# A change to a kernel

A Trainium2 kernel in raw Bass. Each change is traced through the code before it is run; then its result is given, and at the end why.

## The inputs

From the reference program:

~~~python
D_MODEL = 1024
BATCH = 1
SEQ = 256
DEPTH = 2
N_MEM = 256
RMS_EPS = 1e-6
MAX_POS_OFFSET = 1024
MASK_VALUE = -1e30
SSM_GROUPS = 32
SSM_GROUP_CH = 16
SSM_WIDTH = SSM_GROUPS * SSM_GROUP_CH
SSM_STATE = 64
MLA_HEADS = 8
MLA_Q_RANK = 512
MLA_KV_RANK = 256
MLA_NOPE = 64
MLA_ROPE = 32
MLA_V = 64
MLA_WIDTH = MLA_HEADS * MLA_V
ROPE_THETA = 10000.0
Q_BLOCK = 128
HG_HEADS = 4
HG_DK = 128
HG_DV = 128
HG_WIDTH = HG_HEADS * HG_DK
HG_CHUNK = 64
X_HEADS = 4
X_HEAD_DIM = 128
X_WIDTH = X_HEADS * X_HEAD_DIM
D_FF = -(-(8 * D_MODEL) // (3 * 256)) * 256
N_BRANCH = 3
IN_SPLITS = [SSM_WIDTH, MLA_Q_RANK, MLA_KV_RANK, MLA_ROPE,
             HG_HEADS * HG_DK, HG_HEADS * HG_DK, HG_HEADS * HG_DV, HG_HEADS * HG_DV,
             N_BRANCH * D_MODEL]
D_IN = sum(IN_SPLITS)
HEAD_DIM = 64
SWA_Q_HEADS = 8
SWA_KV_HEADS = 2
WINDOW = 128
BLOCK = 128
DIFF_HEADS = 4
DIFF_QK_DIM = 64
DIFF_V_DIM = 2 * DIFF_QK_DIM
D_FF_2 = ((8 * D_MODEL // 3 + 127) // 128) * 128
EPS = 1e-6
def setup_inputs(seed=0):
    out = dict(first_inputs(seed))
    for name, value in second_inputs(seed + 1).items():
        if name != "x":
            out[name + "_2"] = value
    return out
def setup_inputs(seed=0):
    import zlib
    import numpy as np
    out = dict(_drawn_inputs(seed))
    spreads = {}
    factors = {'ssm_lam_re': 8.0,
     'ssm_lam_im': 2.754,
     'ssm_b_re': 3.882,
     'ssm_b_im': 3.739,
     'ssm_c_re': 3.892,
     'ssm_c_im': 3.839,
     'ssm_log_step': 2.934,
     'mla_q_norm': 6.066,
     'norm_cross': 5.526,
     'norm_mem': 2.714,
     'qn_a_2': 8.0,
     'kn_a_2': 8.0,
     'sink_2': 8.0,
     'qn_b_2': 5.236,
     'kn_b_2': 5.571,
     'lk2_2': 3.676,
     'subln_2': 3.592,
     'g_ffn_2': 3.082,
     'conv_b_2': 4.446}
    for name, (base, spread) in spreads.items():
        noise = np.random.default_rng([zlib.crc32(name.encode()), seed]).standard_normal(out[name].shape)
        drawn = base * np.exp(spread * noise) if base else spread * noise
        out[name] = __import__('jax').numpy.asarray(drawn.astype(out[name].dtype))
    for name, factor in factors.items():
        out[name] = (out[name] * factor).astype(out[name].dtype)
    return out
~~~

## The kernel

This version passes the check below. Parts that the changes do not touch are left out, as marked.

~~~python
# ... lines 1 to 3 stand in the diff
from concourse import mybir
ALU = mybir.AluOpType
ACT = mybir.ActivationFunctionType
F32 = mybir.dt.float32
F32R = mybir.dt.float32r
I32 = mybir.dt.int32
U8 = mybir.dt.uint8
AX_X = mybir.AxisListType.X
P = 128
S = 256
TT = S // P
DM = 1024
KT = DM // P
DEPTH = 2
# ... lines 18 to 24 left out
QD = NOPE + ROPE
# ... lines 26 to 28 left out
FT = DFF // P
# ... lines 30 to 32 left out
SWQ, SWKV, DFH = 8, 2, 4
HD = 64
QK_UNITS = [[(0, 8, 0)], [(512, 2, 1), (768, 4, 2)], [(1024, 4, 2), (1280, 4, 3)], [(1536, 4, 3)]]
NU = len(QK_UNITS)
RSLOTS = 4
# ... lines 38 to 40 left out
BANKS = 8
def build(nc, T, out):
# ... lines 43 to 55 stand in the diff
        HG = sb("HG", [P, TT, 512])
        UT = sb("UT", [P, 4, S])
        OT = sb("OT", [P, 8, S])
        PB = sb("PB", [P, 2048])
        W = sb("W", [P, RSLOTS, WCOLS])
        WH = sb("WH", [P, HSLOTS, WCOLS], F32R)
        WL = sb("WL", [P, HSLOTS, WCOLS], F32R)
        IDENT = sb("IDENT", [P, P])
        MASK = sb("MASK", [P, TT, S])
# ... lines 65 to 83 left out
        SINK = sb("SINK", [P, DEPTH, SWQ])
        LAM = sb("LAM", [P, DEPTH, 4])
        SST = sb("SST", [P, 14, 32])
        BT = sb("BT", [P, 4, 2, P])
# ... lines 88 to 96 stand in the diff
        banks = [ctx.enter_context(nc.psum_tensor(f"bank{i}", [P, 512], F32)) for i in range(BANKS)]
        class Sems:
# ... lines 99 to 104 left out
        sem = Sems()
# ... lines 106 to 136 left out
        proj2 = A[:, 0:4608].rearrange("p (t n) -> p t n", t=TT)
        qkT = TB[:, 0:15 * S].rearrange("p (k t) -> p k t", t=S)
# ... lines 139 to 144 stand in the diff
                    for v in (PB[:, 0:512], PB[:, 512:1024], M[:, c:c + 512], M[:, c + 512:c + 1024])]
                   for c in (0, 2048)]
# ... lines 147 to 154 left out
        NR1 = n
        NR2 = 4 * FT
# ... lines 157 to 162 stand in the diff
        R1 = M[:, 0:128]
        R2 = [M[:, 128:256], M[:, 256:384]]
# ... lines 165 to 173 left out
        group = {}
# ... lines 175 to 178 left out
        split_before = {}
# ... lines 180 to 183 left out
        def ahead(name):
            upto = split_before[name]
            while (upto < len(splits) and upto < split_before[name] + AHEAD
                   and splits[upto][0] < chunk_before[name] + RSLOTS):
                upto += 1
            return upto
        def wait_full(eng, name, split_to=None):
# ... lines 191 to 194 left out
        def bank(name):
            return banks[group[name][0]]
        def wait_freed(eng, name):
            b, n = group[name]
            eng.wait_ge(sem[f"bank_free{b}"], n)
        all_maps = [(tag, l, h) for l in range(DEPTH) for tag, n in (("mla", HEADS), ("cross", XH)) for h in range(n)]
        all_maps += [("a2", l, i) for l in range(DEPTH) for i in range(SWQ + 2 * DFH)]
        map_at = {m: n + 1 for n, m in enumerate(all_maps)}
        with_probs = [m for m in all_maps if m[0] != "a2" or m[2] < SWQ or m[2] % 2 == 1]
        probs_at = {m: n + 1 for n, m in enumerate(with_probs)}
        FINAL = 4 * DEPTH
        xn_at = lambda n: n + 1 if n < FINAL else n
        def p_buf(tag, i):
            return Pm2[i % 4] if tag == "a2" else Pm[i % 4]
        def t_buf(tag, i):
            return PT[(i // 2) % 2] if tag == "a2" and i >= SWQ else PT[i % 2]
# ... lines 211 to 214 left out
        def low_done(m):
            who = splits[m][1]
            return f"low_{who}", sum(1 for _, w in splits[:m + 1] if w == who)
# ... lines 218 to 228 stand in the diff
                    pe.wait_ge(sem[f"bank_free{b}"], use - 1)
                return banks[b]
# ... lines 231 to 236 stand in the diff
            def chunk(name, srcs, k, cols, low="dve"):
# ... lines 238 to 263 left out
            def product(out, a, b, at_a, at_b, start, stop):
                if not isinstance(a, (list, tuple)):
                    return pe.matmul(out, at_a(a), at_b(b), start=start, stop=stop, skip_group_check=True)
                for i, (x, y) in enumerate(((0, 0), (0, 1), (1, 0))):
# ... lines 268 to 274 stand in the diff
                    need_rows(act, k0 + kstep)
# ... lines 276 to 282 left out
                    if k0 + kstep == K:
# ... lines 284 to 289 stand in the diff
            def wide_steps(tag, wname, l, act, K, low="dve"):
# ... lines 291 to 359 left out
            fresh = []
# ... lines 361 to 367 stand in the diff
                ps = begin(tag, "s", m)
                for tt in range(TT):
                    ins = pe.matmul(ps[:, tt * S:tt * S + S], qT[:, tt * P:tt * P + P], kT,
                                    start=(tt == 0), stop=(tt == TT - 1), skip_group_check=True)
                end(ins, tag, "s", m)
            def probs_T(tag, m):
                ps = begin(tag, "t", m)
                for kt in range(TT):
                    for tt in range(TT):
                        ins = pe.transpose(ps[:, kt * S + tt * P:kt * S + tt * P + P],
                                           p_buf(tag, m[1])[:, tt, kt * P:kt * P + P], IDENT[:, :])
                end(ins, tag, "t", m)
# ... lines 380 to 443 left out
            def to_T(tag, src, tiles, wait=None):
# ... lines 445 to 453 left out
            for l in range(DEPTH):
# ... lines 455 to 535 left out
                to_T(("hoT", l), lambda tt, h: HV[:, tt, h * P:h * P + P], 4, wait=(sem["ho_ready"], 2 * (l + 1)))
# ... lines 537 to 554 left out
                for h in range(HEADS + 3):
# ... lines 556 to 559 left out
                    if 2 <= h < HEADS + 2:
                        pe.wait_ge(sem["probs"], probs_at["mla", l, h - 2])
# ... lines 562 to 567 left out
                to_T(("mg", l), lambda tt, k: merged[:, tt, k * P:k * P + P], KT, wait=(sem["merged"], 4 * (l + 1)))
# ... lines 569 to 578 left out
                for h in range(XH + 3):
                    if h < XH:
                        scores("cross", (l, h), cqT[:, h, :], ckT[:, h, :])
                    if 2 <= h < XH + 2:
                        pe.wait_ge(sem["probs"], probs_at["cross", l, h - 2])
# ... lines 584 to 643 left out
            for l in range(DEPTH):
# ... lines 645 to 650 left out
                def qk_T(unit, js):
                    pe.wait_ge(sem["roped2"], NU * l + unit + 1)
                    for j in js:
                        ps = begin("qk2", l, j)
                        for k in range(2):
# ... lines 656 to 729 stand in the diff
                input_from("hT", nrm)
# ... lines 731 to 735 left out
        def low_parts(eng, who, done, upto):
            for m in range(done[0], min(upto, len(splits))):
                n, low = splits[m]
# ... lines 739 to 748 left out
        def _(sp):
            sp.dma_start(X[:, :, :], T["x"][0].rearrange("(t p) n -> p t n", p=P)).then_inc(sem["x_rows"], 16)
            def param(dst, src, **how):
                sp.dma_start(dst, src, **how).then_inc(sem["params"], 16)
# ... lines 753 to 760 left out
            def later(dst, src, **how):
                sp.dma_start(dst, src, **how).then_inc(sem["params_later"], 16)
# ... lines 763 to 786 left out
            for n, (name, srcs, k, cols) in enumerate(chunks):
# ... lines 788 to 799 left out
                for i, src in enumerate(srcs):
                    sp.dma_start(dst[:, :, i * part:(i + 1) * part], src).then_inc(sem[f"w_full{n % RSLOTS}"], 16)
            for tt in range(TT):
                for h in range(2):
                    wait_freed(sp, ("f2d", DEPTH - 1, tt, h))
# ... lines 805 to 807 left out
        def _(pool):
            count = [0]
            def link(ins):
                count[0] += 1
                ins.then_inc(sem["pool_chain"], 1)
                pool.wait_ge(sem["pool_chain"], count[0])
            def signal(ins, name, value):
                ins.then_inc(sem[name], 1)
                pool.wait_ge(sem[name], value)
# ... lines 817 to 851 left out
            def split_to(m):
                low_parts(pool, "pool", lows, m)
# ... lines 854 to 887 left out
            wait_full(pool, ("co", DEPTH - 1, XH - 1))
# ... lines 889 to 895 left out
            signal(pool.affine_select(out=MASK[:, :, :], in_=MASK[:, :, :], compare_op=ALU.is_ge, fill=NEG,
                                    base=128, pattern=[[-P, TT], [1, S]], channel_multiplier=-1), "band", 1)
# ... lines 898 to 907 stand in the diff
                    signal(pool.tensor_tensor(v, v, NHALF[:, 0:2], ALU.pow), "yb_rstd", DFH * l + g + 1)
# ... lines 909 to 912 left out
        def _(act):
            count = [0]
            def link(ins):
                count[0] += 1
                ins.then_inc(sem["act_chain"], 1)
                act.wait_ge(sem["act_chain"], count[0])
            def signal(ins, name, value):
                ins.then_inc(sem[name], 1)
                act.wait_ge(sem[name], value)
            def free_after(ins, *name):
                b, n = group[name]
                ins.then_inc(sem[f"bank_free{b}"], 1)
                act.wait_ge(sem[f"bank_free{b}"], n)
# ... lines 926 to 941 left out
            def full(*name):
                wait_full(act, name, split_to)
# ... lines 944 to 949 left out
            def sums_of(n, version):
                split_to(split_before[(*version, TT - 1, 1)])
                for tt in range(TT):
                    for h in range(2):
                        cols = slice(h * 512, h * 512 + 512)
# ... lines 955 to 957 left out
            def norm_rows(n, src, dst=XN):
                split_to(ahead(("hT", n, 0)) - 1)
# ... lines 960 to 965 stand in the diff
                        full("hT", n, k // 2)
                    signal(copy(HTH[:, k, :], bank(("hT", n, k // 2))[:, (k % 2) * S:(k % 2) * S + S],
                                gain(name, l, k, KT)), "ht_high", next_ht())
            def evict(dst, *name, width=512, func=ACT.Copy, scale=1.0):
                full(*name)
                free_after(act.activation(dst, bank(name)[:, 0:width], func, scale=scale), *name)
# ... lines 972 to 980 stand in the diff
                        link(ins)
                    p = p_buf(tag, i)[:, tt, :]
                    ins = act.activation(p, p, ACT.Exp, bias=NMX[:, i % 4, tt:tt + 1], accum_out=SUM[:, i % 4, tt:tt + 1])
                signal(ins, "exps", map_at[tag, *m])
            def aff_high(tag, l):
                for k in range(FT):
# ... lines 987 to 990 left out
                    else:
                        act.wait_ge(*down_used(tag, l, k - KT))
# ... lines 993 to 995 left out
            def high_of(k, n, *name):
                split_to(max(split_before[name], ahead(name) - 1))
                wait_full(act, name)
                highs_done[0] += 1
                signal(copy(HTH[:, k:k + n, :].rearrange("p a b -> p (a b)"), bank(name)[:, 0:n * S]),
                       "in_high", highs_done[0])
            def take_PT(tag, m, i):
                evict(t_buf(tag, i).rearrange("p a b -> p (a b)"), tag, "t", m)
# ... lines 1004 to 1032 left out
            def setup_rest():
                act.wait_ge(sem["setup_dve"], 2 * DEPTH)
# ... lines 1035 to 1042 left out
            for l in range(DEPTH):
# ... lines 1044 to 1192 left out
                    signal(act.activation(aff[:, f, :], bank(("ff", l, f))[:, 0:S], ACT.Silu),
                           "ffn_gate", FT * l + f + 1)
# ... lines 1195 to 1200 stand in the diff
                else:
                    for tt in range(TT):
                        act.wait_ge(sem["x_final"], tt + 1)
                        ins = act.activation(XN[:, tt, :], X[:, tt, :], ACT.Square, accum_out=SSQ[:, nrm, tt:tt + 1])
                    signal(ins, "ssq", nrm + 1)
# ... lines 1206 to 1212 stand in the diff
                            full("p2", l, j, tt)
                            if NU * l + j >= 2:
                                act.wait_ge(sem["qk_ssq"], NU * l + j - 1)
                            n = 64 * sum(u[1] for u in QK_UNITS[j]) if j == NU - 1 else 512
# ... lines 1217 to 1245 stand in the diff
                nrm += 1
                def conv_silu(f):
                    act.wait_ge(sem["conv_taps"], FT * l + f + 1)
                    signal(act.activation(aff[:, f, :], aff[:, f, :], ACT.Silu), "conv_silu", FT * l + f + 1)
                for f in range(FT):
                    full("f2", l, f)
                    wcol = lambda j: PAR[:, C2 + l * NR2 + j * FT + f:C2 + l * NR2 + j * FT + f + 1]
                    signal(act.activation(aff[:, f, :], bank(("f2", l, f))[:, 0:S], ACT.Identity, scale=wcol(1),
                                          bias=wcol(3)), "conv_mid", FT * l + f + 1)
# ... lines 1255 to 1259 left out
        def _(dve):
            count = [0]
            def link(ins):
                count[0] += 1
                ins.then_inc(sem["dve_chain"], 1)
                dve.wait_ge(sem["dve_chain"], count[0])
            def signal(ins, name, value):
                ins.then_inc(sem[name], 1)
                dve.wait_ge(sem[name], value)
            def free_after(ins, *name):
                b, n = group[name]
                ins.then_inc(sem[f"bank_free{b}"], 1)
                dve.wait_ge(sem[f"bank_free{b}"], n)
            lows = [0]
            def split_to(upto):
                low_parts(dve, "dve", lows, upto)
            def full(*name):
                wait_full(dve, name, split_to)
            tt_ = dve.tensor_tensor
            ts_ = dve.tensor_scalar
            stt = dve.scalar_tensor_tensor
            ht_count = [0]
            def norm_rows(n, src, dst=XN):
# ... lines 1283 to 1288 stand in the diff
                        ht_count[0] += 2
# ... lines 1290 to 1300 left out
            def low_of(k, n, *name):
                lows_done[0] += 1
                part = lambda t: t[:, k:k + n, :].rearrange("p a b -> p (a b)")
                split_to(max(split_before[name], ahead(name) - 1))
                dve.wait_ge(sem["in_high"], lows_done[0])
                free_after(tt_(part(HTL), bank(name)[:, 0:n * S], part(HTH).bitcast(F32), ALU.subtract), *name)
# ... lines 1307 to 1319 left out
                link(tt_(t, t, shape_tmp, ALU.subtract))
# ... lines 1321 to 1326 stand in the diff
                p = p_buf(tag, i)
# ... lines 1328 to 1331 left out
                nm = NMX[:, i % 4, :]
                if sink is None:
                    signal(dve.tensor_reduce(nm, p, AX_X, ALU.max, negate=True), "row_max", map_at[tag, *m])
# ... lines 1335 to 1337 left out
            def normalize(tag, m, i):
                dve.wait_ge(sem["exps"], map_at[tag, *m])
                link(dve.reciprocal(SUM[:, i % 4, :], SUM[:, i % 4, :]))
                for tt in range(TT):
                    ins = ts_(p_buf(tag, i)[:, tt, :], p_buf(tag, i)[:, tt, :], SUM[:, i % 4, tt:tt + 1], None, ALU.mult)
                    if tt == 0:
                        link(ins)
                signal(ins, "probs", probs_at[tag, *m])
# ... lines 1346 to 1673 left out
            dve.wait_ge(sem["band"], 1)
# ... lines 1675 to 1680 stand in the diff
                nrm += 1
                for c, (trig, half) in enumerate(((0, 0), (0, 1), (1, 0), (1, 1))):
                    for kind in range(4):
# ... lines 1684 to 1690 stand in the diff
                    signal(dve.tensor_reduce(ssq.rearrange("p (t h) -> p t h", t=TT),
                                             sq2[u % 2][:, :, 0:nh * HD].rearrange("p t (h d) -> p t h d", d=HD),
# ... lines 1693 to 1698 stand in the diff
                        v = proj2[:, :, c0:c0 + n * HD].rearrange("p t (h d) -> p t h d", d=HD)
                        h0 = (c0 - 512 * u) // HD
# ... lines 1701 to 1706 stand in the diff
                                          .broadcast_to([P, TT, n, 32]) for c in range(4)]
# ... lines 1708 to 1716 left out
                        if n == 2:
# ... lines 1718 to 1762 stand in the diff
                nrm += 1
# ... lines 1764 to 1792 left out
~~~

## The check

Each version is built for the chip and then run in the instruction-level simulator with its race detector on. The run must end, and the outputs must be finite and agree with the reference within bounds. A version can fail by a data race, a semaphore race, a deadlock, NaN or inf, wrong values, a read of memory that it has not written, or a refusal by the build. The simulator fills memory that was never written with NaN and refuses most reads of bytes that still belong to an earlier tile.

## Change 1, to the kernel above

~~~diff
--- before.py
+++ after.py
@@ -1,3 +1,4 @@
+import itertools
 from contextlib import ExitStack
 import numpy as np
 import concourse.bass as bass
@@ -43,13 +44,16 @@
     with ExitStack() as ctx:
         def sb(name, shape, dt=F32):
             return ctx.enter_context(nc.sbuf_tensor(name, shape, dt))
+        m_at, _ = nc.bump_sbuf(5760 * 4)
         X = sb("X", [P, TT, DM])
         XN = sb("XN", [P, TT, DM])
         HTH = sb("HTH", [P, KT, S], F32R)
         HTL = sb("HTL", [P, KT, S], F32R)
         A = sb("A", [P, 6144])
         TB = sb("TB", [P, 8192])
-        M = sb("M", [P, 5760])
+        M = nc.alloc_sbuf_tensor_at("M", [P, 5760], F32, offset=m_at)
+        BANDR = nc.alloc_sbuf_tensor_at("BANDR", [P, TT, P], F32R, offset=m_at + 5120 * 4)
+        IDENTR = nc.alloc_sbuf_tensor_at("IDENTR", [P, P], F32R, offset=m_at + (5120 + TT * P) * 4)
         HQ = sb("HQ", [P, HGH, S])
         HK = sb("HK", [P, HGH, S])
         HV = sb("HV", [P, TT, 512])
@@ -88,9 +92,10 @@
         CT = sb("CT", [P, 2, PAIRS, 32])
         QKG = BT[:, 0:2, :, :].rearrange("p a b n -> p (a b n)").rearrange("p (l c d) -> p l c d", l=DEPTH, c=4)
         SUBLN = BT[:, 2, :, :]
-        NMX = sb("NMX", [P, 4, TT])
-        SUM = sb("SUM", [P, 4, TT])
-        SINKE = sb("SINKE", [P, 4, TT])
+        NMX = sb("NMX", [P, 16, TT])
+        SUM = sb("SUM", [P, 16, TT])
+        SINKE = sb("SINKE", [P, SWQ, TT])
+        NSINK = sb("NSINK", [P, DEPTH, SWQ])
         SMALL = sb("SMALL", [P, 64])
         SCR = sb("SCR", [P, 256])
         YSSQ = sb("YSSQ", [P, DFH, TT])
@@ -139,6 +144,8 @@
         sq2 = [TB[:, 4096 + 1024 * i:5120 + 1024 * i].rearrange("p (t n) -> p t n", t=TT) for i in range(2)]
         ro2 = [TB[:, 6144 + 512 * i:6656 + 512 * i].rearrange("p (t h d) -> p t h d", t=TT, d=32) for i in range(2)]
         GR = TB[:, 7168:8192].rearrange("p (c k t d) -> p c k t d", c=4, k=4, t=TT)
+        HT2 = M[:, 3072:5120].rearrange("p (k t) -> p k t", t=S)
+        yat = proj2[:, :, 0:512]
         kdup = M[:, 0:512].rearrange("p (t h d) -> p t h d", t=TT, d=P)
         ybt = M[:, 512:1536].rearrange("p (t n) -> p t n", t=TT)
         Pm, Pm2 = [[v.rearrange("p (t s) -> p t s", t=TT)
@@ -157,6 +164,7 @@
         C2 = NR1
         C3 = C2 + DEPTH * NR2
         CLS = C3 + 4 * PAIRS
+        whole = {"g_attn_2": HT2}
         def gain(name, l, k, per):
             c = at_row[name] + l * per + k
             return PAR[:, c:c + 1]
@@ -218,11 +226,16 @@
         @block.tensor
         def _(pe):
             done = {"n": 0}
+            uses = {}
+            unfinished = set()
             open_at = {}
             def begin(*name):
-                n = done["n"]
+                while done["n"] % BANKS in unfinished:
+                    done["n"] += 1
+                b = done["n"] % BANKS
                 done["n"] += 1
-                b, use = n % BANKS, n // BANKS + 1
+                use = uses[b] = uses.get(b, 0) + 1
+                unfinished.add(b)
                 assert name not in group, name
                 group[name] = (b, use)
                 if use > 1:
@@ -231,6 +244,7 @@
             def end(ins, *name):
                 split_before[name] = len(splits)
                 chunk_before[name] = len(chunks)
+                unfinished.discard(group[name][0])
                 ins.then_inc(sem[f"bank_full{group[name][0]}"], 1)
             def freed(*name):
                 wait_freed(pe, name)
@@ -268,7 +282,10 @@
                     m = pe.matmul(out, at_a(a[x]), at_b(b[y]), start=(start and i == 0), stop=(stop and i == 2),
                                   skip_group_check=True)
                 return m
-            def token_out(tag, wname, l, act, K, c0, cols, low="dve", kstep=2):
+            def token_out(*args, **how):
+                for _ in token_steps(*args, **how):
+                    pass
+            def token_steps(tag, wname, l, act, K, c0, cols, low="dve", kstep=2):
                 ps = [begin(*tag, tt) for tt in range(TT)]
                 for k0 in range(0, K, kstep):
                     n, w = chunk(tag, rows(wname, l, k0, kstep, c0, cols), kstep, cols, low)
@@ -284,6 +301,7 @@
                         release_with(n, (*tag, TT - 1))
                     else:
                         release(n, m)
+                    yield
             def token_out_wide(*args, **how):
                 for _ in wide_steps(*args, **how):
                     pass
@@ -361,7 +379,7 @@
             def input_from(*tag, per=2, tiles=KT):
                 fresh[:] = [((*tag, j), per * j) for j in range(tiles // per)]
             def need_rows(act, k):
-                while act is HT and fresh and k > fresh[0][1]:
+                while any(act is t for t in (HT, *whole.values())) and fresh and k > fresh[0][1]:
                     freed(*fresh.pop(0)[0])
             HT = (HTH, HTL)
             def scores(tag, m, qT, kT):
@@ -656,74 +674,120 @@
                             for tt in range(TT):
                                 m = pe.transpose(ps[:, k * S + tt * P:k * S + tt * P + P], srcs[2 * j + k](tt), IDENT[:, :])
                         end(m, "qk2", l, j)
-                for j in range(5):
-                    token_out(("p2", l, j), "w_in_2", l, HT, KT, 512 * j, 512 if j < 4 else 256, low="pool")
-                    if j == 2:
+                def proj(j, kstep=2):
+                    return token_steps(("p2", l, j), "w_in_2", l, HT2, KT, 512 * j, 512 if j < 4 else 256, low=None,
+                                       kstep=kstep)
+                def window_scores(h):
+                    r = 64 * (h % 2)
+                    ps = begin("a2", "s", (l, h))
+                    for tt in range(TT):
+                        pe.matmul(ps[:, tt * S:tt * S + S], qkT[r:r + 64, h // 2, tt * P:tt * P + P],
+                                  qkT[r:r + 64, 4 + h // 4, :], start=(tt == 0), stop=False, skip_group_check=True)
+                    for tt in range(TT):
+                        c = tt * S + (1 - tt) * P
+                        m = pe.matmul(ps[:, c:c + P], IDENTR[:, :], BANDR[:, tt, :], start=False, stop=(tt == TT - 1),
+                                      skip_group_check=True)
+                    end(m, "a2", "s", (l, h))
+                def window_probs(h):
+                    freed("a2", "s", (l, h))
+                    probs_T("a2", (l, h))
+                def window_out(h):
+                    freed("a2", "t", (l, h))
+                    for tt in range(TT):
+                        if h == 0:
+                            begin("so", l, tt)
+                        ps = bank(("so", l, tt))
+                        for kt in range(TT):
+                            m = pe.matmul(ps[:, h * HD:h * HD + HD], t_buf("a2", h)[:, kt, tt * P:tt * P + P],
+                                          proj2[:, kt, 640 + (h // 4) * HD:640 + (h // 4) * HD + HD],
+                                          start=(h == 0 and kt == 0), stop=(h == SWQ - 1 and kt == TT - 1),
+                                          skip_group_check=True)
+                        if h == SWQ - 1:
+                            end(m, "so", l, tt)
+                def diff_scores(h):
+                    r = 64 * (h % 2)
+                    scores("a2", (l, SWQ + h), qkT[r:r + 64, 6 + h // 2, :], qkT[r:r + 64, 10 + h // 2, :])
+                def diff_probs(g):
+                    i = SWQ + 2 * g + 1
+                    pe.wait_ge(sem["probs"], probs_at["a2", l, i])
+                    probs_T("a2", (l, i))
+                def diff_out(g):
+                    i = SWQ + 2 * g + 1
+                    pt = t_buf("a2", i)
+                    freed("a2", "t", (l, i))
+                    ps = begin("do", l, g)
+                    for tt in range(TT):
+                        for kt in range(TT):
+                            m = pe.matmul(ps[:, tt * P:tt * P + P], pt[:, kt, tt * P:tt * P + P],
+                                          proj2[:, kt, 1792 + g * P:1792 + g * P + P],
+                                          start=(tt == 0 and kt == 0), stop=(tt == 1 and kt == 1),
+                                          skip_group_check=True)
+                    end(m, "do", l, g)
+                def out_T(tag, src, j):
+                    ps = begin(tag, l, j)
+                    for k in range(2):
+                        for tt in range(TT):
+                            m = pe.transpose(ps[:, k * S + tt * P:k * S + tt * P + P],
+                                             src[:, tt, (2 * j + k) * P:(2 * j + k) * P + P], IDENT[:, :])
+                    end(m, tag, l, j)
+                for j in range(3):
+                    for _ in proj(j):
+                        pass
+                    if j == 1:
                         qk_T(0, (0, 1))
-                    if j == 3:
-                        qk_T(1, (2, 3))
-                maps = [("sw", h) for h in range(SWQ)] + [("df", h) for h in range(2 * DFH)]
-                for i in range(len(maps) + 3):
-                    if i == 0:
-                        for j in range(3):
-                            freed("qk2", l, j)
-                    if i == 2:
-                        qk_T(2, (4, 5))
-                    if i == 4:
-                        qk_T(3, (6,))
-                    if i == SWQ:
-                        for j in range(3, 7):
-                            freed("qk2", l, j)
-                    if i < len(maps):
-                        kind, h = maps[i]
-                        r = 64 * (h % 2)
-                        if kind == "sw":
-                            scores("a2", (l, i), qkT[r:r + 64, h // 2, :], qkT[r:r + 64, 4 + h // 4, :])
-                        else:
-                            scores("a2", (l, i), qkT[r:r + 64, 6 + h // 2, :], qkT[r:r + 64, 10 + h // 2, :])
-                    if 2 <= i < len(maps) + 2:
-                        kind, h = maps[i - 2]
-                        if kind == "sw" or h % 2 == 1:
-                            pe.wait_ge(sem["probs"], probs_at["a2", l, i - 2])
-                            probs_T("a2", (l, i - 2))
-                    if i >= 3:
-                        kind, h = maps[i - 3]
-                        pt = t_buf("a2", i - 3)
-                        if kind == "sw":
-                            freed("a2", "t", (l, i - 3))
-                            if h % 2 == 0:
-                                begin("so", l, h // 2)
-                            ps = bank(("so", l, h // 2))
-                            for kt in range(TT):
-                                m = pe.matmul(ps[64 * (h % 2):64 * (h % 2) + 64, 0:S],
-                                              proj2[:, kt, 640 + (h // 4) * HD:640 + (h // 4) * HD + HD],
-                                              pt[:, kt, :], start=(kt == 0), stop=(kt == 1), skip_group_check=True)
-                            if h % 2 == 1:
-                                end(m, "so", l, h // 2)
-                        elif h % 2 == 1:
-                            freed("a2", "t", (l, i - 3))
-                            g = h // 2
-                            ps = begin("do", l, g)
-                            for tt in range(TT):
-                                for kt in range(TT):
-                                    m = pe.matmul(ps[:, tt * P:tt * P + P], pt[:, kt, tt * P:tt * P + P],
-                                                  proj2[:, kt, 1792 + g * P:1792 + g * P + P],
-                                                  start=(tt == 0 and kt == 0), stop=(tt == 1 and kt == 1),
-                                                  skip_group_check=True)
-                            end(m, "do", l, g)
-                    if i == len(maps):
-                        for g in range(SWQ // 2):
-                            freed("so", l, g)
-                        mix = wide_steps(("wo2", l), "w_out_2", l, HT, 8, low="pool")
-                        next(mix)
-                        next(mix)
-                    if i > len(maps):
-                        next(mix)
+                qk_T(1, (2, 3))
+                for j in range(3):
+                    freed("qk2", l, j)
+                pe.wait_ge(sem["band_high"], 1)
+                rest = itertools.chain(proj(3), proj(4, kstep=4))
+                for h in range(SWQ):
+                    window_scores(h)
+                    next(rest, None)
+                    if h >= 1:
+                        window_probs(h - 1)
+                    if h >= 2:
+                        window_out(h - 2)
+                qk_T(2, (4, 5))
+                window_probs(SWQ - 1)
+                window_out(SWQ - 2)
+                qk_T(3, (6,))
+                for j in range(3, 7):
+                    freed("qk2", l, j)
+                diff_scores(0)
+                diff_scores(1)
+                for tt in range(TT):
+                    freed("p2", l, 4, tt)
+                window_out(SWQ - 1)
+                diff_scores(2)
+                diff_scores(3)
+                for tt in range(TT):
+                    freed("so", l, tt)
+                for j in range(2):
+                    out_T("yaT", yat, j)
+                diff_probs(0)
+                mix = wide_steps(("wo2", l), "w_out_2", l, HT, 8, low="pool")
                 for g in range(DFH):
-                    freed("do", l, g)
-                to_T(("ybT", l), lambda tt, k: ybt[:, tt, k * P:k * P + P], 4)
-                for j in range(2):
-                    freed("ybT", l, j)
+                    if g < 2:
+                        diff_scores(2 * g + 4)
+                        diff_scores(2 * g + 5)
+                    if g == 0:
+                        for j in range(2):
+                            freed("yaT", l, j)
+                    next(mix)
+                    if g == DFH - 1:
+                        for i in range(2):
+                            freed("do", l, i)
+                        out_T("ybT", ybt, 0)
+                    diff_out(g)
+                    if g < DFH - 1:
+                        diff_probs(g + 1)
+                freed("ybT", l, 0)
+                next(mix)
+                next(mix)
+                for i in range(2, DFH):
+                    freed("do", l, i)
+                out_T("ybT", ybt, 1)
+                freed("ybT", l, 1)
                 for _ in mix:
                     pass
                 norm_T(nrm)
@@ -898,10 +962,8 @@
             for l in range(DEPTH):
                 norm_rstd(nrm, halves=l > 0)
                 nrm += 1
-                split_to(ahead(("p2", l, 4, 1)))
                 for g in range(DFH):
-                    if g == DFH - 1:
-                        split_to(split_before["do", l, g] + 1)
+                    split_to(ahead(("do", l, g)))
                     pool.wait_ge(sem["yb_sq"], DFH * l + g + 1)
                     v = YSSQ[:, g, :]
                     link(pool.tensor_scalar(v, v, 1.0 / P, EPS, ALU.mult, ALU.add))
@@ -960,6 +1022,15 @@
                 act.wait_ge(sem["rstd"], n + 1)
                 signal(copy(dst[:, 0, :], src[:, 0, :], RSTD[:, n, 0:1]), "xn_act", xn_at(n))
             def norm_cols(n, name, l):
+                if name in whole:
+                    dst = whole[name]
+                    split_to(ahead(("hT", n, 0)))
+                    for j in range(0, KT // 2, 2):
+                        full("hT", n, j)
+                        ps = bank(("hT", n, j))
+                        link(copy(dst[:, 2 * j, :], ps[:, 0:S], gain(name, l, 2 * j, KT)))
+                        free_after(copy(dst[:, 2 * j + 1, :], ps[:, S:2 * S], gain(name, l, 2 * j + 1, KT)), "hT", n, j)
+                    return
                 split_to(ahead(("hT", n, 0)))
                 for k in range(KT):
                     if k % 2 == 0:
@@ -972,9 +1043,17 @@
             two = lambda buf, j: buf[:, 2 * j:2 * j + 2, :].rearrange("p a b -> p (a b)")
             def exps(tag, m, i):
                 act.wait_ge(sem["row_max"], map_at[tag, *m])
-                if tag == "a2" and i < SWQ:
-                    signal(act.activation(SINKE[:, i % 4, :], NMX[:, i % 4, :], ACT.Exp, bias=SINK[:, m[0], i:i + 1]),
-                           "sink_exp", SWQ * m[0] + i + 1)
+                if tag == "a2":
+                    if i < SWQ:
+                        link(act.activation(SINKE[:, i, :], NMX[:, i, :], ACT.Exp, bias=SINK[:, m[0], i:i + 1]))
+                    ps = bank((tag, "s", m))
+                    for tt in range(TT):
+                        ins = act.activation(p_buf(tag, i)[:, tt, :], ps[:, tt * S:tt * S + S], ACT.Exp,
+                                             bias=NMX[:, i, tt:tt + 1], accum_out=SUM[:, i, tt:tt + 1])
+                        if tt < TT - 1:
+                            link(ins)
+                    free_after(ins, tag, "s", m)
+                    return
                 ins = None
                 for tt in range(TT):
                     if ins is not None:
@@ -1195,6 +1274,11 @@
                 aff_high("ff", l)
             sums_of(nrm, ("ffd", DEPTH - 1))
             nrm += 1
+            act.wait_ge(sem["band"], 1)
+            link(copy(IDENTR[:, :], IDENT[:, :]))
+            for tt in range(TT):
+                ins = copy(BANDR[:, tt, :], MASK[:, tt, (1 - tt) * P:(2 - tt) * P])
+            signal(ins, "band_high", 1)
             for l in range(DEPTH):
                 if l:
                     sums_of(nrm, ("f2d", l - 1))
@@ -1206,7 +1290,7 @@
                 norm_rows(nrm, X)
                 norm_cols(nrm, "g_attn_2", l)
                 nrm += 1
-                for j in range(5):
+                def take_proj(j):
                     for tt in range(TT):
                         width = 512 if j < 4 else 256
                         if j < NU:
@@ -1217,29 +1301,53 @@
                             signal(act.activation(sq2[j % 2][:, tt, 0:n], bank(("p2", l, j, tt))[:, 0:n], ACT.Square),
                                    "qk_sq", 2 * (NU * l + j) + tt + 1)
                         evict(proj2[:, tt, 512 * j:512 * j + width], "p2", l, j, tt, width=width)
-                    for t in {2: (0, 1), 3: (2, 3)}.get(j, ()):
-                        evict(two(qkT, t), "qk2", l, t)
-                n_maps = SWQ + 2 * DFH
-                for i in range(n_maps + 3):
-                    for t in {2: (4, 5), 4: (6,)}.get(i, ()):
-                        evict(two(qkT, t), "qk2", l, t)
-                    if i < n_maps:
+                def take_qk(*js):
+                    for j in js:
+                        evict(two(qkT, j), "qk2", l, j)
+                def out_squares(g):
+                    full("do", l, g)
+                    ps = bank(("do", l, g))
+                    link(act.activation(SCR[:, 0:P], ps[:, 0:P], ACT.Square, accum_out=YSSQ[:, g, 0:1]))
+                    signal(act.activation(SCR[:, 0:P], ps[:, P:2 * P], ACT.Square, accum_out=YSSQ[:, g, 1:2]),
+                           "yb_sq", DFH * l + g + 1)
+                def diff_exps(g):
+                    for i in (SWQ + 2 * g, SWQ + 2 * g + 1):
                         exps("a2", (l, i), i)
-                    if 2 <= i < n_maps + 2 and (i - 2 < SWQ or i % 2 == 1):
-                        take_PT("a2", (l, i - 2), i - 2)
-                    if i >= 4 and i % 2 == 0 and i - 3 < SWQ:
-                        high_of((i - 4) // 2, 1, "so", l, (i - 4) // 2)
-                    if i >= 3 and i - 3 >= SWQ and i % 2 == 0:
-                        g = (i - 3 - SWQ) // 2
-                        full("do", l, g)
-                        ps = bank(("do", l, g))
-                        link(act.activation(SCR[:, 0:P], ps[:, 0:P], ACT.Square,
-                                            accum_out=YSSQ[:, g, 0:1]))
-                        signal(act.activation(SCR[:, 0:P], ps[:, P:2 * P], ACT.Square,
-                                              accum_out=YSSQ[:, g, 1:2]),
-                               "yb_sq", DFH * l + g + 1)
+                def take_diff(g):
+                    i = SWQ + 2 * g + 1
+                    take_PT("a2", (l, i), i)
+                take_proj(0)
+                take_proj(1)
+                take_qk(0, 1)
+                take_proj(2)
+                take_qk(2, 3)
+                for h in range(SWQ):
+                    exps("a2", (l, h), h)
+                    if h == 3:
+                        take_proj(3)
+                    if h == 5:
+                        take_proj(4)
+                    if h >= 1:
+                        take_PT("a2", (l, h - 1), h - 1)
+                take_qk(4, 5)
+                take_PT("a2", (l, SWQ - 1), SWQ - 1)
+                take_qk(6)
+                diff_exps(0)
+                diff_exps(1)
                 for j in range(2):
-                    high_of(4 + 2 * j, 2, "ybT", l, j)
+                    high_of(2 * j, 2, "yaT", l, j)
+                take_diff(0)
+                diff_exps(2)
+                out_squares(0)
+                take_diff(1)
+                diff_exps(3)
+                out_squares(1)
+                take_diff(2)
+                out_squares(2)
+                take_diff(3)
+                high_of(4, 2, "ybT", l, 0)
+                out_squares(3)
+                high_of(6, 2, "ybT", l, 1)
                 sums_of(nrm, ("wo2", l))
                 norm_rows(nrm, X)
                 norm_cols(nrm, "g_ffn_2", l)
@@ -1283,6 +1391,16 @@
                 dve.wait_ge(sem["rstd"], n + 1)
                 signal(ts_(dst[:, 1, :], src[:, 1, :], RSTD[:, n, 1:2], None, ALU.mult), "xn_dve", xn_at(n))
             def norm_cols(n, name, l):
+                if name in whole:
+                    dst = whole[name]
+                    split_to(ahead(("hT", n, 0)))
+                    for j in range(1, KT // 2, 2):
+                        full("hT", n, j)
+                        ps = bank(("hT", n, j))
+                        link(ts_(dst[:, 2 * j, :], ps[:, 0:S], gain(name, l, 2 * j, KT), None, ALU.mult))
+                        free_after(ts_(dst[:, 2 * j + 1, :], ps[:, S:2 * S], gain(name, l, 2 * j + 1, KT), None, ALU.mult),
+                                   "hT", n, j)
+                    return
                 split_to(ahead(("hT", n, 0)))
                 for k in range(KT):
                     if k % 2 == 0:
@@ -1321,6 +1439,14 @@
             def row_max(tag, m, i, scale, mask, sink=None):
                 full(tag, "s", m)
                 ps = bank((tag, "s", m))[:, :].rearrange("p (t s) -> p t s", t=TT)
+                if tag == "a2":
+                    nm = NMX[:, i, :]
+                    ins = dve.tensor_reduce(nm, ps, AX_X, ALU.max, negate=True)
+                    if sink is not None:
+                        link(ins)
+                        ins = ts_(nm, nm, sink, None, ALU.min)
+                    signal(ins, "row_max", map_at[tag, *m])
+                    return
                 before = (tag, "t", (m[0], i - 4))
                 if before in group:
                     full(*before)
@@ -1675,6 +1801,9 @@
             dve.wait_ge(sem["gains2"], 16 * 5)
             for l in range(DEPTH):
                 link(ts_(SUBLN[:, l, :], SUBLN[:, l, :], 1.0 - LINIT[l], None, ALU.mult))
+                for kind in (0, 2):
+                    link(ts_(QKG[:, l, kind, :], QKG[:, l, kind, :], HD ** -0.5, None, ALU.mult))
+            link(ts_(NSINK[:, :, :], SINK[:, :, :], -1.0, None, ALU.mult))
             for l in range(DEPTH):
                 norm_rows(nrm, X)
                 norm_cols(nrm, "g_attn_2", l)
@@ -1684,7 +1813,8 @@
                         ins = tt_(GR[:, c, kind, :, :], RC2[:, :, trig, :],
                                   QKG[:, l, kind:kind + 1, 32 * half:32 * half + 32].broadcast_to([P, TT, 32]), ALU.mult)
                 link(ins)
-                for u, parts in enumerate(QK_UNITS):
+                def norm_rope(u):
+                    parts = QK_UNITS[u]
                     nh = 8 if u < NU - 1 else sum(x[1] for x in parts)
                     ssq, rstd = HSSQ[:, u % 2, 0:TT * nh], HRSTD[:, u % 2, 0:TT * nh]
                     dve.wait_ge(sem["qk_sq"], 2 * (NU * l + u + 1))
@@ -1693,6 +1823,7 @@
                                              AX_X, ALU.add), "qk_ssq", NU * l + u + 1)
                     link(ts_(ssq, ssq, 1.0 / HD, EPS, ALU.mult, ALU.add))
                     link(rsqrt(rstd, ssq, SMALL[:, 32:32 + TT * nh], SMALL[:, 48:48 + TT * nh].bitcast(I32)))
+                    yield
                     for tt in range(TT):
                         wait_freed(dve, ("p2", l, u, tt))
                     for c0, n, kind in parts:
@@ -1701,6 +1832,7 @@
                         r = rstd.rearrange("p (t h o) -> p t h o", t=TT, o=1)[:, :, h0:h0 + n, :]
                         link(tt_(v, v, r.broadcast_to([P, TT, n, HD]), ALU.mult))
                     for c0, n, kind in parts:
+                        yield
                         v = proj2[:, :, c0:c0 + n * HD].rearrange("p t (h d) -> p t h d", d=HD)
                         x1, x2 = v[:, :, :, 0:32], v[:, :, :, 32:64]
                         c1, c2, s1, s2 = [GR[:, c, kind, :, :].rearrange("p t (o d) -> p t o d", o=1)
@@ -1718,45 +1850,71 @@
                             for c in range(2):
                                 link(dve.tensor_copy(kdup[:, :, :, c * HD:c * HD + HD], v))
                     signal(ins, "roped2", NU * l + u + 1)
-                n_maps = SWQ + 2 * DFH
-                for i in range(n_maps + 4):
-                    if i < n_maps:
-                        sw = i < SWQ
-                        row_max("a2", (l, i), i, HD ** -0.5, MASK[:, :, :] if sw else None,
-                                sink=SINK[:, l, i:i + 1] if sw else None)
-                    if 1 <= i < n_maps + 1:
-                        j = i - 1
-                        if j < SWQ:
-                            dve.wait_ge(sem["sink_exp"], SWQ * l + j + 1)
-                            dve.wait_ge(sem["exps"], map_at["a2", l, j])
-                            link(tt_(SUM[:, j % 4, :], SUM[:, j % 4, :], SINKE[:, j % 4, :], ALU.add))
-                            normalize("a2", (l, j), j)
-                        elif j % 2 == 1:
-                            dve.wait_ge(sem["exps"], map_at["a2", l, j])
-                            link(dve.reciprocal(SUM[:, j % 4, :], SUM[:, j % 4, :]))
-                            link(dve.reciprocal(SUM[:, (j - 1) % 4, :], SUM[:, (j - 1) % 4, :]))
-                            link(ts_(SUM[:, j % 4, :], SUM[:, j % 4, :], LAM[:, l, 2:3], None, ALU.mult))
-                            for tt in range(TT):
-                                link(ts_(Pm2[j % 4][:, tt, :], Pm2[j % 4][:, tt, :], SUM[:, j % 4, tt:tt + 1], None, ALU.mult))
-                                ins = stt(Pm2[j % 4][:, tt, :], Pm2[(j - 1) % 4][:, tt, :], SUM[:, (j - 1) % 4, tt:tt + 1],
-                                          Pm2[j % 4][:, tt, :], ALU.mult, ALU.add)
-                                if tt == 0:
-                                    link(ins)
-                            signal(ins, "probs", probs_at["a2", l, j])
-                    if i >= 5 and i % 2 == 1 and i - 5 < SWQ:
-                        low_of((i - 5) // 2, 1, "so", l, (i - 5) // 2)
-                    if i - 4 >= SWQ and (i - 4) % 2 == 1:
-                        g = (i - 4 - SWQ) // 2
-                        dve.wait_ge(sem["yb_rstd"], DFH * l + g + 1)
-                        ps = bank(("do", l, g))
-                        for tt in range(TT):
-                            ins = stt(ybt[:, tt, g * P:g * P + P], ps[:, tt * P:tt * P + P], YSSQ[:, g, tt:tt + 1],
-                                      SUBLN[:, l, :], ALU.mult, ALU.mult)
-                            if tt == 0:
-                                link(ins)
-                        free_after(ins, "do", l, g)
+                def max_of(i):
+                    row_max("a2", (l, i), i, 1.0, None, sink=NSINK[:, l, i:i + 1] if i < SWQ else None)
+                def window_norm():
+                    for h in range(SWQ):
+                        wait_freed(dve, ("a2", "s", (l, h)))
+                    link(tt_(SUM[:, 0:SWQ, :], SUM[:, 0:SWQ, :], SINKE[:, :, :], ALU.add))
+                    link(dve.reciprocal(SUM[:, 0:SWQ, :], SUM[:, 0:SWQ, :]))
+                    for tt in range(TT):
+                        full("so", l, tt)
+                        r = SUM[:, 0:SWQ, tt:tt + 1].broadcast_to([P, SWQ, HD])
+                        free_after(tt_(yat[:, tt, :].rearrange("p (h d) -> p h d", d=HD),
+                                       bank(("so", l, tt))[:, :].rearrange("p (h d) -> p h d", d=HD), r, ALU.mult),
+                                   "so", l, tt)
+                def diff_mix(g):
+                    i = SWQ + 2 * g
+                    for j in (i, i + 1):
+                        wait_freed(dve, ("a2", "s", (l, j)))
+                    link(dve.reciprocal(SUM[:, i:i + 2, :], SUM[:, i:i + 2, :]))
+                    link(ts_(SUM[:, i + 1, :], SUM[:, i + 1, :], LAM[:, l, 2:3], None, ALU.mult))
+                    p1, p2 = p_buf("a2", i), p_buf("a2", i + 1)
+                    for tt in range(TT):
+                        link(ts_(p2[:, tt, :], p2[:, tt, :], SUM[:, i + 1, tt:tt + 1], None, ALU.mult))
+                        ins = stt(p2[:, tt, :], p1[:, tt, :], SUM[:, i, tt:tt + 1], p2[:, tt, :], ALU.mult, ALU.add)
+                        if tt == 0:
+                            link(ins)
+                    signal(ins, "probs", probs_at["a2", l, i + 1])
+                def diff_norm(g):
+                    dve.wait_ge(sem["yb_rstd"], DFH * l + g + 1)
+                    ps = bank(("do", l, g))
+                    for tt in range(TT):
+                        ins = stt(ybt[:, tt, g * P:g * P + P], ps[:, tt * P:tt * P + P], YSSQ[:, g, tt:tt + 1],
+                                  SUBLN[:, l, :], ALU.mult, ALU.mult)
+                        if tt == 0:
+                            link(ins)
+                    free_after(ins, "do", l, g)
+                for u in range(2):
+                    for _ in norm_rope(u):
+                        pass
+                rest = itertools.chain(norm_rope(2), norm_rope(3))
+                for h in range(SWQ):
+                    max_of(h)
+                    next(rest, None)
+                for _ in rest:
+                    pass
+                max_of(SWQ)
+                max_of(SWQ + 1)
+                window_norm()
+                max_of(SWQ + 2)
+                max_of(SWQ + 3)
+                diff_mix(0)
                 for j in range(2):
-                    low_of(4 + 2 * j, 2, "ybT", l, j)
+                    low_of(2 * j, 2, "yaT", l, j)
+                max_of(SWQ + 4)
+                max_of(SWQ + 5)
+                diff_mix(1)
+                max_of(SWQ + 6)
+                max_of(SWQ + 7)
+                diff_norm(0)
+                diff_mix(2)
+                diff_norm(1)
+                diff_mix(3)
+                low_of(4, 2, "ybT", l, 0)
+                diff_norm(2)
+                diff_norm(3)
+                low_of(6, 2, "ybT", l, 1)
                 add_x("wo2", l)
                 norm_rows(nrm, X)
                 norm_cols(nrm, "g_ffn_2", l)
~~~

### Trace

1. The hunks in order:
   - Import: adds `itertools`.
   - Allocation: M moves to a fixed address (5760 floats). BANDR aliases M columns 5120..5375 and IDENTR aliases 5376..5503, both F32R.
   - Statistics: NMX and SUM grow to 16 rows, SINKE to 8; NSINK is new.
   - Views: HT2 = M[3072:5120], yat = proj2[:, :, 0:512], and `whole`.
   - `begin`/`end`: unfinished banks are skipped, and uses are counted per bank.
   - `token_out` becomes the generator `token_steps`; `need_rows` also accepts HT2.
   - PE layer body: window scores get the band by matmul; "so" is now one bank per tt; "yaT" is new; diff maps are reordered.
   - Pool: split points move.
   - ACT: whole-norm copies, `exps` reading PSUM, band copy, new order, "exps" no longer signalled for a2.
   - DVE: whole-norm copies, `row_max` straight from PSUM, scaled QKG, NSINK, `norm_rope` as a generator, `window_norm`, `diff_mix`, new order. "probs" is signalled only by `diff_mix` in a2.

2. Allocation. BANDR ends at 5120 + 256 = 5376, IDENTR at 5504, below 5760. HT2 ends at 5120, and Pm2 takes M[2048:3072], kdup M[0:512], ybt M[512:1536]. None of these printed views overlap. The views of lines 106 to 136 are left out, so whether another phase uses M above 3072 stays open. Growth is 24 + 24 + 8 + 16 floats per partition, which is small.

3. Band. The tt=0 matmul adds MASK columns 128:256 at offset 128; tt=1 adds columns 0:128 at offset 256. Are the diagonal blocks left unmasked wrongly? The printed select keeps 128 - 128·tt + s - p >= 0, that is q - s <= 128, with no causal term. Inside a diagonal block |q - s| <= 127, so this select masks nothing there. Lines 889 to 895, which prepare MASK, are left out, so a symmetric band is the likely reading only. ACT waits on "band" before copying, and PE on "band_high" before its first read.

4. PSUM accumulation. In a score bank the first tt=0 matmul has start and clears the bank's bits. The tt=1 matmul then overwrites columns 256:512, and the two band matmuls add. In "so" only h == 0, kt == 0 has start; later heads write disjoint 64-column pieces whose bits are clear, then add at kt=1. This agrees with the Trainium skill's PSUM page on `first_mm`: one clear per bank, disjoint columns afterwards.

5. `begin`. Could all eight banks be unfinished, so that the Python loop never ends? In the window phase two "so", two "p2" and one other are open; in the mix phase the `wide_steps` outputs are open while "do" and transposes finish at once. With two rows of 1024 outputs, wide needs four banks. There is room.

6. Window loop order. `norm_rope(2)` has one yield after rsqrt and one for each of two parts. DVE's `next(rest, None)` uses these at h = 0, 1, 2. At h = 3 it ends unit 2 and enters unit 3, waiting for qk_sq 4·2 = 8 in layer 0. DVE has already issued `max_of(3)`, so ACT can run `exps` for h=3 and then `take_proj(3)`. PE runs the fourth step of proj(3) at h = 3. ACT's `take_proj(3)` needs qk_ssq 2, which units 0 and 1 supplied. No cycle closes here.

7. Probability buffers. ACT writes Pm2[0] for h=4 after `take_PT` of h=2, so the transpose of h=0 has ended. Maps 12 and 13 reuse buffers 0 and 1 after `take_diff(0)`, which follows DVE's mix and PE's transpose. This closes.

8. HT2 and counters. ACT writes row pairs j = 0, 2 and DVE j = 1, 3; each frees its hT bank, and `need_rows` waits on all four in proj(0). "in_high" gets yaT 0, 1 then ybT 0, 1 on ACT, and `low_of` asks for them in the same order on DVE, so the counts agree. The mix advances four steps on yaT rows, two after ybT 0, and the rest after ybT 1.

9. "row_max". Every one of the 16 maps still signals it, in rising i, with `map_at`. The counts agree. "exps" is no longer waited on for a2: `diff_mix` uses `wait_freed` on the score banks, and `window_norm` does the same.

10. "probs". The value table is unchanged:
   `with_probs = [m for m in all_maps if m[0] != "a2" or m[2] < SWQ or m[2] % 2 == 1]`.
   Phase 1 contributes 2·(8 + 4) = 24 maps, numbers 1 to 24. Layer 0 of a2 then numbers window maps 0..7 as 25..32, and map 9 as 33.
   - Who increments for maps 0..7 now? The old increment was `normalize("a2", (l, j), j)`, which is removed.
   - `window_norm` only links on dve_chain and frees the "so" banks. ACT's a2 branch of `exps` ends with `free_after(ins, tag, "s", m)` and returns. `window_probs` on PE merely waits for that free.
   - So no instruction supplies the eight increments.

11. Following it: after phase 1 the semaphore is 24. DVE reaches `diff_mix(0)`, where g = 0, i = 8, and runs `signal(ins, "probs", probs_at["a2", l, i + 1])`. The increment brings the semaphore to 25. `dve.wait_ge(sem[name], value)` then waits for 33. The other increments in a2 come from the later `diff_mix` calls on DVE's own queue, behind this wait. PE's `diff_probs(0)` likewise does `pe.wait_ge(sem["probs"], probs_at["a2", l, i])` with 33. ACT then stops at `take_diff(0)`, for a transpose bank that PE never fills.

12. Could the wait be met some other way? The remaining "probs" users are `normalize` for mla and cross, all spent before phase 2; those 24 are exactly the first 24 table entries. Even all eight diff signals over both layers would reach only 32. The stop holds on every schedule.

13. Weighing: the M aliases outside the printed views and the unseen mask preparation are open but only possible. The missing eight "probs" increments are certain. The wait is met in layer 0 of the second block, before any output is stored. The forecast is a hang with DVE waiting for 33 at a semaphore value of 25.

Verdict before the run: it deadlocks (chance of passing: 3 in 100).

### Result

The version deadlocked.

~~~text
DeadlockException: Deadlock detected!
simulate(): machine quiescent with 7 timeline(s) still parked — deadlock:
  Core 0: DVE waits for an instruction of its own.
  Core 0: DVE is stuck at I-20741 (EventSemaphore, just before kernel.py:1424): probs (Sem139) is 25 and must be >= 33. DVE I-20765 (TensorScalarPtr, kernel.py:1875) would add 1, but comes 14 instructions after this wait, on the same engine; 6 more instructions would add to it.
  Core 0: PE is stuck at I-7612 (EventSemaphore, just before kernel.py:395): probs (Sem139) is 25 and must be >= 33. DVE I-20765 (TensorScalarPtr, kernel.py:1875) would add 1, but comes 14 instructions after I-20741, where DVE is stuck; 6 more instructions would add to it. What has yet to be added would bring it only to 32.
  Core 0: ACT is stuck at I-16169 (Activation, kernel.py:1042): bank_full7 (Sem121) is 52 and must be >= 53. PE I-7616 (Matmult, kernel.py:395) would add 1, but comes 4 instructions after I-7612, where PE is stuck; 17 more instructions would add to it.
  Core 0: SP is stuck at I-12082 (DMACopy, kernel.py:865): low_pool (Sem110) is 134 and must be >= 135. PL I-13140 (TensorTensor, kernel.py:808) would add 1, but PL is stuck at it; 13 more instructions would add to it.
  Core 0: PL is stuck at I-13140 (TensorTensor, kernel.py:808): high (Sem152) is 302 and must be >= 303. ACT I-16183 (Activation, kernel.py:988) would add 1, but comes 8 instructions after I-16169, where ACT is stuck; 145 more instructions would add to it.
~~~

## Trying a fix

Steps 10 and 11 found it: DVE and PE need `probs` at 33 while it stands at 25. `with_probs` still numbers eight window maps per layer, whose increments the change removed. The table must number only odd differential maps; fake increments would merely hide that. Other printed counters match.

~~~diff
--- before.py
+++ after.py
@@ -209,5 +209,5 @@
         all_maps += [("a2", l, i) for l in range(DEPTH) for i in range(SWQ + 2 * DFH)]
         map_at = {m: n + 1 for n, m in enumerate(all_maps)}
-        with_probs = [m for m in all_maps if m[0] != "a2" or m[2] < SWQ or m[2] % 2 == 1]
+        with_probs = [m for m in all_maps if m[0] != "a2" or (m[2] >= SWQ and m[2] % 2 == 1)]
         probs_at = {m: n + 1 for n, m in enumerate(with_probs)}
         FINAL = 4 * DEPTH
~~~

Phase 1 keeps numbers 1 to 24. The differential maps become 25 to 28 in layer 0 and 29 to 32 in layer 1, one increment each, in DVE's order. The printed bank rotation beside four mix outputs also closes. What could still show is a second fault behind the stop: an unseen use of M over the band copies, weight-split ordering around the mix, or wrong values. These rest on left-out lines, so passing is likely but not certain. Chance of passing: 77 in 100.

The patched version passed the check.

The run confirms that giving the differential maps the numbers 25 to 32 ends the stop and that the outputs stay within bounds; the patched version was not run on a chip. The patch cures the fault: it changes only wait values, adds no order and gives up no overlap or part of the change. The forecast's remarks on unseen uses of M and on weight splits were guesses at left-out lines.

## Why change 1 failed

The rule comes from the code and the message: a wait needs enough increments that can come before it. Before the change, `normalize("a2", (l, j), j)` signalled "probs" for each window map and so kept the table true. The window transposes need no such number now: `window_probs` waits on the freed score bank. A chip would hang as well (not run): the Trainium skill's page on debugging hangs lists unsatisfiable semaphore waits as a cause.

The trace in hindsight. Steps 10 to 12 decided it, and they hold: 24 increments before a2, number 33 demanded of map 9, value 25 reached, and 32 as the most that could ever come.

Recounted also: step 6 (three yields in unit 2, then a wait for 8), step 7 (maps 12 and 13 on buffers 0 and 1), and step 2 (5376, 5504, and growth of 24 + 24 + 8 + 16).

Steps 2 and 3 left the earlier uses of M and the preparation of MASK open, since those lines are left out; step 5's four wide banks were inferred. The patched version passes with all of these unchanged, so in the simulator they cause no failure. The run showed no second fault.

To carry over. When a change removes the instructions that increment a semaphore for some items, recount the table that numbers the waits: no wait value may exceed the increments already made plus those that can still come before it.
